# A change to a kernel

A Trainium2 kernel in raw Bass. Each change is traced through the code before it is run; then its result is given, and at the end why.

## The inputs

From the reference program:

~~~python
D_MODEL = 1024
BATCH = 1
SEQ = 256
DEPTH = 2
N_MIXERS = 2
N_CONV_LAYERS = (DEPTH + 1) // 2
N_SSD_LAYERS = DEPTH // 2
RMS_EPS = 1e-6
FFN_RESIDUAL_WEIGHT = 0.5
D_FF = 2816
SC_WIDTH = 3
SSD_EXPAND = 2
D_INNER = SSD_EXPAND * D_MODEL
SSD_HEAD_DIM = 64
SSD_HEADS = D_INNER // SSD_HEAD_DIM
SSD_GROUPS = 8
SSD_HPG = SSD_HEADS // SSD_GROUPS
D_STATE = 128
SSD_CONV_WIDTH = 4
SSD_CONV_DIM = D_INNER + 2 * SSD_GROUPS * D_STATE
SSD_IN_DIM = D_INNER + SSD_CONV_DIM + SSD_HEADS
SSD_CHUNK = 128
N_MEM = 256
XA_HEADS = 4
XA_HEAD_DIM = D_MODEL // XA_HEADS
kernel_name = "hybrid_shortconv_ssd_macaron_memxattn"
~~~

The reference program's inputs, by name, type and shape:

~~~text
x: float32 [1, 256, 1024]
mem: float32 [1, 256, 1024]
ffn_norm: float32 [2, 2, 1024]
ffn_w_gate_up: float32 [2, 2, 1024, 5632]
ffn_w_down: float32 [2, 2, 2816, 1024]
mix_norm: float32 [2, 1024]
conv_w_in: float32 [1, 1024, 3072]
conv_kernel: float32 [1, 3, 1024]
conv_w_out: float32 [1, 1024, 1024]
ssd_w_in: float32 [1, 1024, 6176]
ssd_conv_kernel: float32 [1, 4, 4096]
ssd_conv_bias: float32 [1, 4096]
ssd_dt_bias: float32 [1, 32]
ssd_a_log: float32 [1, 32]
ssd_d_skip: float32 [1, 32]
ssd_gate_norm: float32 [1, 2048]
ssd_w_out: float32 [1, 2048, 1024]
xa_norm: float32 [2, 1024]
xa_mem_norm: float32 [2, 1024]
xa_w_q: float32 [2, 1024, 1024]
xa_w_kv: float32 [2, 1024, 2048]
xa_w_o: float32 [2, 1024, 1024]
final_norm: float32 [1024]
~~~

## The kernel

This version passes the check below. Parts that the changes do not touch are left out, as marked.

~~~python
from contextlib import ExitStack
import numpy as np
import concourse.bass as bass
from concourse import mybir
F32 = mybir.dt.float32
F32R = mybir.dt.float32r
ALU = mybir.AluOpType
ACT = mybir.ActivationFunctionType
AX = mybir.AxisListType
P = 128
SEQ = 256
D_MODEL = 1024
KT = D_MODEL // P
D_FF = 2816
FT = D_FF // P
# ... lines 16 to 18 left out
GROUPS = 8
HPG = 4
HD = 64
SSD_HEADS = GROUPS * HPG
CHUNK = 128
D_INNER = SSD_HEADS * HD
# ... lines 25 to 31 stand in the diff
AHEAD = 3
N_NORMS = 11
C_GAIN = 0
C_EYE = C_GAIN + N_NORMS * KT
C_CONVK = C_EYE + P
C_SSDK = C_CONVK + KT * 3
C_SSDB = C_SSDK + 32 * 4
C_GATE = C_SSDB + 32
C_DTB = C_GATE + IT
# ... lines 41 to 54 stand in the diff
LAST_NORM = 8
def plan():
    first, uses, n, used = {}, {}, 0, [0] * 4
# ... lines 58 to 64 stand in the diff
    return first, uses, n
def trunk(nc, x_t, mem_t, small, w_gu, w_down, w_conv_in, w_conv_out, w_z, w_xbc, w_dt, w_ssd_out,
          w_q, w_k, w_v, w_o, out_t):
    first, uses, n_units = plan()
    width = []
    for _, units, w in PHASES:
        width += [w] * units
    with ExitStack() as ctx:
        def sb(name, shape, dt=F32):
            return ctx.enter_context(nc.sbuf_tensor(name, shape, dt))
        def sb_at(name, shape, dt=F32):
# ... lines 76 to 79 left out
        def sem(name):
            return ctx.enter_context(nc.semaphore(name))
        x = sb("x", [P, KT, SEQ])
        h = sb("h", [P, 2, KT, SEQ], F32R)
        h_hi, h_lo = h[:, 0], h[:, 1]
        a, a_hi_at = sb_at("a", [P, 2, FT, SEQ], F32R)
        a_hi, a_lo, a_lo_at = a[:, 0], a[:, 1], a_hi_at + 4 * FT * SEQ
        raw = sb("raw", [P, SLOTS, DOWN_W])
        w_hi, w_hi_at = zip(*(sb_at(f"w_hi{s}", [P, DOWN_W], F32R) for s in range(SLOTS)))
        w_lo, w_lo_at = zip(*(sb_at(f"w_lo{s}", [P, DOWN_W], F32R) for s in range(SLOTS)))
# ... lines 90 to 96 left out
        decay = nc.alloc_sbuf_tensor_at("decay", [P, GROUPS, 2, HPG * CHUNK], F32, offset=mark + (-mark) % 32)
# ... lines 98 to 100 left out
        def over(name, shape, dt=F32):
            t = nc.alloc_sbuf_tensor_at(name, shape, dt, offset=at[0])
            at[0] += 4 * int(np.prod(shape[1:]))
            return t
# ... lines 105 to 115 stand in the diff
        t1, t2, gate = ([t[:, i] for i in range(2)] for t in (t1_all, t2_all, gate_all))
        padded = sb("padded", [P, 4 + SEQ])
        acc = [sb(f"acc{i}", [P, SEQ]) for i in range(2)]
        corr = [sb(f"corr{i}", [P, SEQ]) for i in range(2)]
# ... lines 120 to 127 left out
        xn = sb("xn", [P, 2, GW])
        xd = sb("xd", [P, 2, GW])
        normed = [t[:, i] for t in (t1_all, t2_all, gate_all, xd) for i in range(2)]
        y_off, xs = t1
        y = [t2_all, sb("y1", [P, 2, GW])]
        sq_y, zs = sq[2], gate_all
        mem_sq, mem_ssq = acc
        var_y, rms_y = sb("var_y", [P, 2]), sb("rms_y", [P, 2])
        rms_n, rms_mem_n, var_n, root_n, sum_y, root_y = (
# ... lines 137 to 149 stand in the diff
        unit_done = sem("unit_done")
        evac = [sem(f"evac{b}") for b in range(4)]
        corr_ready, t_ready = sem("corr_ready"), sem("t_ready")
        silu_ready = sem("silu_ready")
        ahi_ready, a_ready = sem("ahi_ready"), sem("a_ready")
        x_ready = sem("x_ready")
        hhi_ready, h_ready = sem("hhi_ready"), sem("h_ready")
        sq_ready, ssq_step, mem_step = sem("sq_ready"), sem("ssq_step"), sem("mem_step")
        ss_done, rms_n_ready, spread_done, rms_ready = (sem(n) for n in ("ss_done", "rms_n_ready", "spread_done", "rms_ready"))
        consts = sem("consts")
        ones_set, pads_set = sem("ones_set"), sem("pads_set")
        dve_step, act_step, pool_step = sem("dve_step"), sem("act_step"), sem("pool_step")
        mem_hi, mem_lo = sem("mem_hi"), sem("mem_lo")
        kv_hi, k_ready = sem("kv_hi"), sem("k_ready")
# ... lines 164 to 175 stand in the diff
        y_done, yo_done, zs_ready, y_ready, ysq_ready, yn_ready = (
            sem(n) for n in ("y_done", "yo_done", "zs_ready", "y_ready", "ysq_ready", "yn_ready"))
        yt_done, yhi_ready, yt_ready = sem("yt_done"), sem("yhi_ready"), sem("yt_ready")
        out_ready, out_landed = sem("out_ready"), sem("out_landed")
        def at_least(eng, s, value):
            if isinstance(value, int) and value <= 0:
                return
            eng.wait_ge(s, value)
        def gain(b, k):
            return cst[:, C_GAIN + b * KT + k:C_GAIN + b * KT + k + 1]
        def col(c0, i):
            return cst[:, c0 + i:c0 + i + 1]
# ... lines 188 to 190 left out
        CONV_A, Q_A = FT, {0: FT + KT, 1: 3 * FT + 2 * KT}
        X_COUNT = {n: KT * i for i, n in enumerate(("down0", "conv_out", "o0", "down1", "down2", "o1", "down3"))}
        pair_first, pair_count = {}, 0
        for name, units, _ in PHASES:
# ... lines 195 to 200 stand in the diff
        def x_signal(phase, k):
            if phase in X_COUNT:
                return x_ready, X_COUNT[phase] + k + 1
            b, use = bank_use(phase, k)
# ... lines 205 to 214 stand in the diff
        @block.sync
        def _(sp):
            sp.dma_start(cst[:, 0:C_CONVK], small[:, 0:C_CONVK]).then_inc(gain_in, 16)
            def load(n, src, i=0):
                at_least(sp, lo_ready, n - SLOTS + 1 + SLOTS * i)
                sp.dma_start(raw[:, n % SLOTS, 0:width[n]], src).then_inc(landed[n % SLOTS], 16)
            def load_x(c):
                sp.dma_start(x[:, 2 * c:2 * c + 2, :], x_t[:, 2 * c:2 * c + 2, :]).then_inc(x_in[c], 16)
            def load_phase(name, w, units):
# ... lines 224 to 231 left out
                if name == "gu0":
                    sp.dma_start(cst[:, C_CONVK:C_ALL], small[:, C_CONVK:C_ALL]).then_inc(cst_in, 16)
                    sp.dma_start(mem[:, :, :], mem_t).then_inc(mem_in, 16)
# ... lines 235 to 237 left out
                else:
                    with sp.Fori(1, units // SLOTS) as i:
                        for s in range(SLOTS):
                            load(n0 + s, w[bass.ds(i * SLOTS + s, 1)].rearrange("a p n -> p (a n)"), i)
# ... lines 242 to 255 stand in the diff
            sp.wait_ge(out_landed, 16 * KT)
        @block.scalar
        def _(act):
            def copy(out, in_, scale=1.0):
                return nc.scalar.activation(out, in_, ACT.Copy, scale=scale)
            def split(n, i=0):
                if n >= n_units:
                    return
                s = n % SLOTS
                act.wait_ge(landed[s], 16 * (n // SLOTS + 1) + 16 * i)
                at_least(act, unit_done, n - SLOTS + 1 + SLOTS * i)
                copy(w_hi[s][:, 0:width[n]], raw[:, s, 0:width[n]]).then_inc(hi_ready, 1)
# ... lines 268 to 292 left out
            def corr_copy(b, k, n, i=0):
                act.wait_ge(unit_done, n + 1 + 4 * i)
                copy(corr[k % 2][:, :], bank[b][:, SEQ:]).then_inc(corr_ready, 1)
# ... lines 296 to 354 left out
            def attention(layer):
                n0 = first[f"q{layer}"]
                for s in range(24):
# ... lines 358 to 365 left out
                    for h in range(HEADS):
                        if s == 11 + 2 * h:
                            act.wait_ge(max_ready, HEADS * layer + h + 1)
                            for tt in range(2):
                                nc.scalar.activation(probs[h][:, tt, :], bank[5][:, tt * 256:tt * 256 + 256], ACT.Exp,
                                                     bias=neg_mx[:, tt:tt + 1], accum_out=tot[:, tt:tt + 1]).then_inc(exp_ready, 1)
# ... lines 372 to 394 left out
            def new_mem(layer, k):
                copy(mn_hi[:, k, :], mem[:, k, :], gain(NORM_MEM + layer, k)).then_inc(mem_hi, 1)
            def pt_part(layer, h):
                act.wait_ge(pt_done, HEADS * layer + h + 1)
                at_least(act, o_done, HEADS * layer + h)
                copy(pt_hi[:, :, :], bank[6][:, 0:512].rearrange("p (a n) -> p a n", a=2)).then_inc(pthi_ready, 1)
# ... lines 401 to 421 stand in the diff
                        nc.scalar.activation(d["e"][:, :, :], d["abs"][:, :, :], ACT.Exp, scale=-1.0).then_inc(dt_e, 1)
# ... lines 423 to 447 stand in the diff
                    if t < SSD_UNITS:
                        split(nx + t + AHEAD)
                    g = G - 4
                    if 0 <= g < GROUPS and q == 1:
                        act.wait_ge(yt_done, g + 1)
                        for u in range(2):
                            j = 2 * g + u
                            copy(a_hi[:, j, :], bank[5][:, u * SEQ:u * SEQ + SEQ], col(C_GATE, j)).then_inc(yhi_ready, 1)
# ... lines 456 to 463 left out
                    if 0 <= g < GROUPS and q == 2:
                        act.wait_ge(state_done, g + 1)
                        at_least(act, yo_done, g)
                        copy(state, bank[4][:, 0:GW]).then_inc(st_ready, 1)
                    g = G - 1
                    if 0 <= g < GROUPS:
                        if q == 1:
                            act.wait_ge(cb_done, 2 * g + 2)
                            at_least(act, state_done, g - 1)
                            copy(b_nat[g % 2], bank[6][:, 256:384]).then_inc(bn_ready, 1)
                        if q == 2:
# ... lines 475 to 485 stand in the diff
                        if q == 1:
                            at_least(act, y_ready, g)
                            nc.scalar.activation(zs[:, :, :], z[:, :, g * GW:g * GW + GW], ACT.Silu).then_inc(zs_ready, 1)
                    g = G - 3
# ... lines 490 to 521 left out
                    square(0, k)
                split(n)
            for k in range(6, KT):
                square(0, k)
# ... lines 526 to 533 stand in the diff
            ssd()
            attention(1)
            ffn(3)
        @block.vector
        def _(dve):
            chain = [0]
            def step(ins):
                chain[0] += 1
                ins.then_inc(dve_step, 1)
                dve.wait_ge(dve_step, chain[0])
            def tt(out, a, b, op=ALU.mult):
                return nc.vector.tensor_tensor(out, a, b, op)
            def stt(out, a, scalar, b, op0=ALU.mult, op1=ALU.mult):
                return nc.vector.scalar_tensor_tensor(out=out, in0=a, scalar=scalar, in1=b, op0=op0, op1=op1)
            def rest_of(lo, value, hi):
                return tt(lo, value, hi.bitcast(F32), ALU.subtract)
            def split(n, i=0):
                if n >= n_units:
                    return
                s = n % SLOTS
                dve.wait_ge(hi_ready, n + 1 + SLOTS * i)
                rest_of(w_lo[s][:, 0:width[n]], raw[:, s, 0:width[n]], w_hi[s][:, 0:width[n]]).then_inc(lo_ready, 1)
# ... lines 556 to 734 left out
                project_out(f"o{layer}", 1, 4, None)
            def mem_rest(layer, k):
                dve.wait_ge(mem_hi, KT * layer + k + 1)
                stt(mn_lo[:, k, :], mem[:, k, :], gain(NORM_MEM + layer, k), mn_hi[:, k, :].bitcast(F32),
# ... lines 739 to 750 stand in the diff
                step(stt(d["c"][:, :, :], d["u"][:, :, :], -1.0, d["e"][:, :, :], op0=ALU.add, op1=ALU.subtract))
                step(nc.vector.reciprocal(d["inv"][:, :, :], d["u"][:, :, :]))
                step(tt(d["c"][:, :, :], d["c"][:, :, :], d["inv"][:, :, :]))
                dve.wait_ge(dt_ln, 1)
# ... lines 755 to 791 stand in the diff
                    g = G - 4
                    if 0 <= g < GROUPS and q == 1:
                        dve.wait_ge(yhi_ready, 2 * g + 2)
                        for u in range(2):
                            j = 2 * g + u
                            stt(a_lo[:, j, :], bank[5][:, u * SEQ:u * SEQ + SEQ], col(C_GATE, j),
                                a_hi[:, j, :].bitcast(F32), op1=ALU.subtract).then_inc(yt_ready, 1)
# ... lines 799 to 825 left out
                    if 0 <= g < GROUPS and q == 2:
                        dve.wait_ge(xd_ready, g + 1)
                        at_least(dve, yt_done, g - 1)
                        dve.wait_ge(y_done, g + 1)
                        tt(y[g % 2][:, :, :], bank[7][:, :].rearrange("p (a n) -> p a n", a=2), xd[:, :, :], ALU.add).then_inc(y_added, 1)
                    g = G - 1
# ... lines 832 to 846 stand in the diff
                            tt(xs.rearrange("p (r n) -> p r n", r=HPG),
                               xn[:, 0, :].rearrange("p (r n) -> p r n", r=HPG), heads_over(dsd, g)).then_inc(xs_ready, 1)
                for k in range(KT):
                    dve.wait_ge(unit_done, nx + SSD_UNITS + k + 1)
                    b, use = bank_use("ssd_out", k)
                    tt(x[:, k, :], bank[b][:, k // 4 * SEQ:k // 4 * SEQ + SEQ], x[:, k, :], ALU.add).then_inc(evac[b], 1)
# ... lines 853 to 920 left out
                def step(ins, done=pool_step):
                    ins.then_inc(done, 1)
                    if done is pool_step:
                        chain[0] += 1
                        pool.wait_ge(pool_step, chain[0])
# ... lines 926 to 962 left out
        def _(pe):
            def mm(out, lhs, rhs, start, stop, check=False):
                return nc.tensor.matmul(out, lhs, rhs, start=start, stop=stop, skip_group_check=check)
            def three(out, lh, ll, rh, rl, start, stop, check=False):
                mm(out, lh, rh, start, False, check)
                mm(out, lh, rl, False, False, check)
                return mm(out, ll, rh, False, stop, check)
# ... lines 970 to 974 left out
            def unit(n, out, blocks, k0, r, start, stop, i=0, ready=None, check=False, part=None):
                s = n % SLOTS
                pe.wait_ge(lo_ready, n + 1 + SLOTS * i)
                for k in part or range(blocks):
                    if ready:
                        pe.wait_ge(ready[0], ready[1] + k0 + k + 1)
                    w = slice(k * P, k * P + P)
                    ins = three(out[:, 0:SEQ], w_hi[s][:, w], w_lo[s][:, w], r[:, 0, k0 + k, :], r[:, 1, k0 + k, :],
                                start and k == 0, stop and k == blocks - 1, check)
                if k == blocks - 1:
                    ins.then_inc(unit_done, 1)
            def pair_unit(n, out, blocks, k0, r, start, stop, i=0, ready=None, part=None):
                s = n % SLOTS
                pe.wait_ge(lo_ready, n + 1 + SLOTS * i)
                for k in part or range(blocks):
                    if ready:
                        pe.wait_ge(ready[0], ready[1] + k0 + k + 1)
                    w = slice(k * P, k * P + P)
                    ins = pairs(out, w_hi[s][:, w], w_lo[s][:, w], r[:, :, k0 + k, :], start and k == 0, stop and k == blocks - 1)
                if k == blocks - 1:
                    ins.then_inc(unit_done, 1)
# ... lines 996 to 1004 left out
            def norm_sums(b):
                at_least(pe, rms_ready, SS_INDEX[b])
                if b == "mem":
                    pe.wait_ge(mem_step, 2 * KT + 2)
                    terms = [mem_ssq]
                else:
                    pe.wait_ge(ssq_step, ADDS * (b + 1))
                    pe.wait_ge(sq_ready, KT * (b + 1))
                    terms = [ssq, sq[(KT - 1) % 3]]
                for t in range(2):
                    for i, term in enumerate(terms):
                        ins = mm(bank[4][:, 256 + 2 * t:258 + 2 * t], term[:, t * P:t * P + P], ones[:, 0:2], i == 0, i == len(terms) - 1)
                ins.then_inc(ss_done, 1)
            def norm_spread(b):
                pe.wait_ge(rms_n_ready, SS_INDEX[b] + 1)
                source = rms_mem_n if b == "mem" else rms_n
                for t in range(2):
                    ins = nc.tensor.transpose(bank[4][:, t * P:t * P + P], source[:, t:t + 1].broadcast_to((P, P)), cst[:, C_EYE:C_EYE + P])
                ins.then_inc(spread_done, 1)
            def free(phase, t, banks=4, i=0):
                b, use = bank_use(phase, t, banks)
                at_least(pe, evac[b], use + i)
                return bank[b]
# ... lines 1028 to 1077 left out
            def natural_unit(n, outs, k0, l_hi, l_lo, start, stop, ready=None):
                s = n % SLOTS
                pe.wait_ge(lo_ready, n + 1)
                for k in range(4):
                    if ready:
                        pe.wait_ge(ready[0], ready[1] + k0 + k + 1)
                    w = slice(k * 256, k * 256 + 256)
                    for t in range(2):
                        lt = slice(t * P, t * P + P)
                        ins = three(outs[t][:, 0:256], l_hi[:, k0 + k, lt], l_lo[:, k0 + k, lt], w_hi[s][:, w], w_lo[s][:, w],
                                    start and k == 0, stop and k == 3)
                ins.then_inc(unit_done, 1)
            def attention(layer):
# ... lines 1091 to 1093 left out
                for s in range(KT, 24):
                    if s < 2 * KT:
                        t = s - KT
                        unit(n0 + s, free(f"k{layer}", t), KT, 0, mn, True, True,
                             ready=(mem_lo, KT * layer) if t == 0 else None)
                    else:
                        c, u = divmod(s - 2 * KT, 2)
                        if u == 0:
                            outs = [free(f"v{layer}", 2 * c + t) for t in range(2)]
# ... lines 1103 to 1122 left out
            def output_tile(layer, t, k0, k1):
# ... lines 1124 to 1132 left out
                                k == 0, k == KT - 1)
                if k1 == KT:
                    ins.then_inc(unit_done, 1)
            def wait_v(layer, h):
# ... lines 1137 to 1189 stand in the diff
                        unit(nx + t, half(out, k), KT, 0, a, k < 4, False,
                             ready=(yt_ready, 0) if k == 0 else None, check=True)
# ... lines 1192 to 1201 stand in the diff
                        ins.then_inc(cb_done, 1)
                        nc.tensor.transpose(bank[6][:, 256:384], act_xbc[0][:, 0:P], cst[:, C_EYE:C_EYE + P]).then_inc(cb_done, 1)
                    g = G - 4
                    if 0 <= g < GROUPS and q == 0:
                        pe.wait_ge(yn_ready, 2 * g + 2)
                        pe.wait_ge(xn_ready, min(g + 3, GROUPS))
                        pe.wait_ge(xd_ready, min(g + 3, GROUPS))
# ... lines 1209 to 1214 left out
                    if 0 <= g < GROUPS and q == 1:
# ... lines 1216 to 1222 left out
                        for c in range(2):
                            for r in range(HPG):
                                mc = slice(c * 512 + r * P, c * 512 + r * P + P)
                                xc = slice(r * HD, r * HD + HD)
                                ins = mm(bank[7][:, c * GW + r * HD:c * GW + r * HD + HD], m[g % 2][:, mc], xn[:, c, xc], True, True)
                        ins.then_inc(y_done, 1)
                    if 0 <= g < GROUPS and q == 3:
                        pe.wait_ge(st_ready, g + 1)
                        mm(bank[4][:, 256:512], c_t[g % 3][:, P:2 * P], state, True, True).then_inc(yo_done, 1)
# ... lines 1232 to 1239 stand in the diff
                                ins = nc.tensor.transpose(bank[5][:, c * 256 + u * P:c * 256 + u * P + P],
                                                          act_xbc[2 + u][:, c * P:c * P + P], cst[:, C_EYE:C_EYE + P])
                        ins.then_inc(xt_done, 1)
                for k in range(KT):
                    out = bank[k] if k < 4 else free("ssd_out", k)
                    unit(nx + SSD_UNITS + k, half(out, k), KT, KT, a, False, True,
                         ready=(yt_ready, 0) if k == 0 else None, check=True)
# ... lines 1247 to 1251 left out
            for t in range(KT):
                pair_unit(first["conv_out"] + t, free("conv_out", t), KT, 0, a, True, True,
                     ready=(a_ready, CONV_A) if t == 0 else None)
# ... lines 1255 to 1262 left out
def _units(w):
    k, m = w.shape
    return w.reshape(k // P, P, m // P, P).transpose(2, 1, 0, 3).reshape(m // P, P, k)
def _halves(w, parts):
    u = _units(w)
    m, _, k = u.shape
    return u.reshape(m, P, parts, k // parts).transpose(0, 2, 1, 3).reshape(m * parts, P, k // parts)
# ... lines 1270 to 1275 stand in the diff
    return np.broadcast_to(v.reshape(1, -1), (P, v.size))
def kernel(**inputs):
    import concourse.bacc as bacc
    from concourse.bass_utils import run_bass_kernel_spmd
# ... lines 1280 to 1282 left out
    ssd_in = t["ssd_w_in"][0]
    xbc = ssd_in[:, D_INNER:D_INNER + 4096].reshape(D_MODEL, 32, P)
    order = [i for g in range(GROUPS) for i in (16 + g, 24 + g, 2 * g, 2 * g + 1)]
    ones = np.ones((P, P), np.float32)
    upper = np.triu(ones)
    gains = [t["ffn_norm"][0, 0], t["mix_norm"][0], t["xa_norm"][0], t["ffn_norm"][0, 1], t["ffn_norm"][1, 0],
             t["mix_norm"][1], t["xa_norm"][1], t["ffn_norm"][1, 1], t["final_norm"], t["xa_mem_norm"][0], t["xa_mem_norm"][1]]
    small = np.concatenate([
        *[_tiles(g) for g in gains], np.eye(P, dtype=np.float32),
        t["conv_kernel"][0].reshape(3, KT, P).transpose(2, 1, 0).reshape(P, KT * 3),
        t["ssd_conv_kernel"][0].reshape(4, 32, P)[:, order].transpose(2, 1, 0).reshape(P, 128),
# ... lines 1294 to 1300 stand in the diff
        "small": small,
        "w_gu": np.stack([_units(w) for w in gu]),
# ... lines 1303 to 1311 stand in the diff
        "w_v": np.stack([_natural(w[:, D_MODEL:]) for w in t["xa_w_kv"]]),
        "w_o": np.stack([_units(w) for w in t["xa_w_o"]]),
    }
    arrays = {k: np.ascontiguousarray(v) for k, v in arrays.items()}
# ... lines 1316 to 1321 left out
~~~

## The check

Each version is built for the chip and then run in the instruction-level simulator with its race detector on. The run must end, and the outputs must be finite and agree with the reference within bounds. A version can fail by a data race, a semaphore race, a deadlock, NaN or inf, wrong values, a read of memory that it has not written, or a refusal by the build. The simulator fills memory that was never written with NaN and refuses most reads of bytes that still belong to an earlier tile.

## Change 1, to the kernel above

~~~diff
--- before.py
+++ after.py
@@ -25,7 +25,6 @@
 IT = D_INNER // P
 GW = D_INNER // GROUPS
 EPS = 1e-6
-MASKED = -1e30
 UNIT_W = KT * P
 DOWN_W = FT // 2 * P
 SLOTS = 4
@@ -41,14 +40,14 @@
 C_ALOG = C_DTB + SSD_HEADS
 C_DSKIP = C_ALOG + SSD_HEADS
 C_TRI = C_DSKIP + SSD_HEADS
-C_MASK = C_TRI + P
-C_ALL = C_MASK + P
+C_PICK = C_TRI + P
+C_ALL = C_PICK + SSD_HEADS
 NORM_MIX0, NORM_XA0, NORM_MIX1, NORM_XA1, NORM_FINAL, NORM_MEM = 1, 2, 5, 6, 8, 9
 PHASES = [
     ("gu0", 44, UNIT_W), ("down0", 16, DOWN_W), ("conv_in", 24, UNIT_W), ("conv_out", 8, UNIT_W),
     ("q0", 8, UNIT_W), ("k0", 8, UNIT_W), ("v0", 8, UNIT_W), ("o0", 8, UNIT_W),
     ("gu1", 44, UNIT_W), ("down1", 16, DOWN_W), ("gu2", 44, UNIT_W), ("down2", 16, DOWN_W),
-    ("z", 16, UNIT_W), ("xbc", 32, UNIT_W), ("ssd_out", 16, UNIT_W),
+    ("dt", 1, UNIT_W), ("z", 16, UNIT_W), ("xbc", 32, UNIT_W), ("ssd_out", 16, UNIT_W),
     ("q1", 8, UNIT_W), ("k1", 8, UNIT_W), ("v1", 8, UNIT_W), ("o1", 8, UNIT_W),
     ("gu3", 44, UNIT_W), ("down3", 16, DOWN_W),
 ]
@@ -58,7 +57,7 @@
     for name, units, _ in PHASES:
         first[name], uses[name] = n, list(used)
         n += units
-        tiles = units // 2 if name[:4] == "down" or name == "ssd_out" else units
+        tiles = units // 2 if name[:4] == "down" or name in ("z", "ssd_out") else units if units > 1 else 0
         banks = 2 if name[:4] == "down" else 4
         for b in range(banks):
             used[b] += tiles // banks
@@ -105,11 +104,12 @@
         probs_all = nc.alloc_sbuf_tensor_at("probs", [P, HEADS, 2, N_MEM], F32, offset=at[0])
         probs = [probs_all[:, h] for h in range(HEADS)]
         m = over("m", [P, 2 * HPG * CHUNK])
-        wdt = over("wdt", [P, KT, SSD_HEADS])
+        rows = over("rows", [P, SEQ], F32R)
+        cb = over("cb", [P, SEQ])
         assert at[0] <= nc.sbuf_base
         cst = sb("cst", [P, C_ALL])
         ones = sb("ones", [P, P])
-        eye_r, mask_r = (sb(n, [P, P], F32R) for n in ("eye_r", "mask_r"))
+        pick = sb("pick", [P, SSD_HEADS], F32R)
         ssq, sq = sb("ssq", [P, SEQ]), [sb(f"sq{i}", [P, SEQ]) for i in range(3)]
         rms, rms_k, rms_mem = sb("rms", [P, SEQ]), sb("rms_k", [P, SEQ]), sb("rms_mem", [P, SEQ])
         t1_all, t2_all, gate_all = (sb(n, [P, 2, SEQ]) for n in ("t1", "t2", "gate"))
@@ -137,13 +137,14 @@
             sb(n, [P, 2]) for n in ("rms_n", "rms_mem_n", "var_n", "root_n", "sum_y", "root_y"))
         H = SSD_HEADS
         d = {n: sb("dt_" + n, [P, 2, H]) for n in ("sp", "nacum")}
-        for i, n in enumerate(("x", "abs", "e", "u", "ln", "c", "inv", "da")):
+        for i, n in enumerate(("x", "abs", "e", "u", "ln", "c", "inv")):
             c0 = UNIT_W + SEQ + i % 2 * 2 * H
             d[n] = raw[:, i // 2, c0:c0 + 2 * H].rearrange("p (c h) -> p c h", c=2)
         a_exp, e_acum, dsd, rest = (sb(n, [P, H]) for n in ("a_exp", "e_acum", "dsd", "rest"))
+        da = corr[1][:, :].rearrange("p (c h) -> p c h", c=2)
         tri = cst[:, C_TRI:C_TRI + P]
         bank = [ctx.enter_context(nc.psum_tensor(f"bank{i}", [P, 512], F32)) for i in range(8)]
-        mem_in, gain_in, cst_in, dt_in = sem("mem_in"), sem("gain_in"), sem("cst_in"), sem("dt_in")
+        mem_in, gain_in, cst_in = sem("mem_in"), sem("gain_in"), sem("cst_in")
         x_in = [sem(f"x_in{c}") for c in range(KT // 2)]
         landed = [sem(f"landed{s}") for s in range(SLOTS)]
         hi_ready, lo_ready = sem("hi_ready"), sem("lo_ready")
@@ -164,12 +165,14 @@
         s_done, max_ready, exp_ready, probs_ready = sem("s_done"), sem("max_ready"), sem("exp_ready"), sem("probs_ready")
         pt_done, pthi_ready, pt_ready = sem("pt_done"), sem("pthi_ready"), sem("pt_ready")
         o_done, ohi_ready, o_ready = sem("o_done"), sem("ohi_ready"), sem("o_ready")
-        dt_done, dt_x, dt_e, dt_u, dt_ln, dt_a = (sem(n) for n in ("dt_done", "dt_x", "dt_e", "dt_u", "dt_ln", "dt_a"))
+        dt_sum, dt_done, dt_x, dt_e, dt_u, dt_ln = (sem(n) for n in ("dt_sum", "dt_done", "dt_x", "dt_e", "dt_u", "dt_ln"))
         da_ready = sem("da_ready")
         acum_done, acum_ready, acum_exp, dsd_ready = sem("acum_done"), sem("acum_ready"), sem("acum_exp"), sem("dsd_ready")
-        l_done, decay_ready = sem("l_done"), sem("decay_ready")
-        normed_ready, conv_begun, xbc_ready, y_added = (sem(n) for n in ("normed_ready", "conv_begun", "xbc_ready", "y_added"))
-        cb_done, bn_ready, m_ready = sem("cb_done"), sem("bn_ready"), sem("m_ready")
+        row_hi, row_rest, row_lo, rows_ready = (sem(n) for n in ("row_hi", "row_rest", "row_lo", "rows_ready"))
+        l_done, diff_ready, decay_ready = sem("l_done"), sem("diff_ready"), sem("decay_ready")
+        normed_ready, nhi_ready, nh_ready = sem("normed_ready"), sem("nhi_ready"), sem("nh_ready")
+        conv_begun, xbc_ready, y_added = (sem(n) for n in ("conv_begun", "xbc_ready", "y_added"))
+        cb_done, cb_ready, bn_ready, m_ready = sem("cb_done"), sem("cb_ready"), sem("bn_ready"), sem("m_ready")
         xt_done, xn_ready, xd_ready, xs_ready = sem("xt_done"), sem("xn_ready"), sem("xd_ready"), sem("xs_ready")
         state_done, st_ready = sem("state_done"), sem("st_ready")
         yoff_ready, ysum_ready, rmsy_ready = sem("yoff_ready"), sem("ysum_ready"), sem("rmsy_ready")
@@ -195,6 +198,9 @@
             if name in X_COUNT or name[:2] == "gu":
                 pair_first[name] = pair_count
                 pair_count += KT if name in X_COUNT else units
+            if name == "down2":
+                pair_first["dt"] = pair_count
+                pair_count += 1
         OUT_NORM = {"down0": 1, "conv_out": 2, "o0": 3, "down1": 4, "down2": 5, "ssd_out": 6, "o1": 7, "down3": 8}
         SS_INDEX = {0: 0, "mem": 1, 1: 2, 2: 3, 3: 4, 4: 5, 5: 6, 6: 7, 7: 8, 8: 9}
         ADDS = KT - 2
@@ -205,10 +211,11 @@
             return evac[b], use + 1
         def a_out(k):
             return mem[:, k, :]
-        H_FIRST = [KT * (b + (b > NORM_MIX1)) for b in range(LAST_NORM)]
-        H_EXTRA = KT * (NORM_MIX1 + 1)
+        H_FIRST = [KT * b for b in range(LAST_NORM)]
+        H_NORMED = 8
+        PAIRS = GROUPS * HPG // 2
         def decays_by(s):
-            return 0 if s < 4 else min(14, (s - 3) * 14 // 12)
+            return 0 if s < 5 else min(PAIRS, s - 4 if s < 12 else 2 * s - 15)
         SSD_STEPS = 4 * (GROUPS + 3) + 2
         SSD_UNITS = 4 * GROUPS + KT
         block = ctx.enter_context(nc.Block())
@@ -242,14 +249,14 @@
             sources = {"gu": w_gu, "down": w_down, "q": w_q, "k": w_k, "v": w_v, "o": w_o}
             whole = {"conv_in": w_conv_in, "conv_out": w_conv_out, "z": w_z, "xbc": w_xbc, "ssd_out": w_ssd_out}
             for name, units, _ in PHASES:
-                if name in whole:
+                if name == "dt":
+                    load(first["dt"], w_dt[0])
+                elif name in whole:
                     load_phase(name, whole[name], units)
                 else:
                     load_phase(name, sources[name[:-1]][int(name[-1])], units)
                 if name == "ssd_out":
                     sp.dma_start(mem[:, :, :], mem_t).then_inc(mem_in, 16)
-                if name == "down1":
-                    sp.dma_start(wdt[:, :, :], w_dt).then_inc(dt_in, 16)
             for k in range(KT):
                 sp.wait_ge(out_ready, k + 1)
                 sp.dma_start(out_t[:, k, :], a_out(k)).then_inc(out_landed, 16)
@@ -401,21 +408,26 @@
             def o_part(layer, h):
                 act.wait_ge(o_done, HEADS * layer + h + 1)
                 copy(a_hi[:, 2 * h:2 * h + 2, :], bank[7][:, 0:512].rearrange("p (a n) -> p a n", a=2)).then_inc(ohi_ready, 1)
-            def decays(l):
-                g, c = l // 2, l % 2
-                act.wait_ge(l_done, l + 1)
-                for r in range(HPG):
-                    hd = g * HPG + r
-                    ins = nc.scalar.activation(decay[:, g, c, r * P:r * P + P], bank[5 + l % 2][:, r * P:r * P + P],
-                                               ACT.Exp, bias=d["nacum"][:, c, hd:hd + 1])
-                ins.then_inc(decay_ready, 1)
+            def decays(j):
+                g, r = j // 2, j % 2 * 2
+                act.wait_ge(diff_ready, j + 1)
+                pair = decay[:, g, :, r * P:r * P + 2 * P]
+                nc.scalar.activation(pair, pair, ACT.Exp).then_inc(decay_ready, 1)
+            def evict_z(c):
+                act.wait_ge(unit_done, first["z"] + 4 * c + 4)
+                for tt in range(2):
+                    b = 2 * (c % 2) + tt
+                    copy(z[:, tt, c * 512:c * 512 + 512], bank[b][:, :], rms_n[:, tt:tt + 1]).then_inc(evac[b], 1)
+            def normed_hi(k):
+                act.wait_ge(normed_ready, k + 1)
+                copy(a_hi[:, H_NORMED + k, :], normed[k]).then_inc(nhi_ready, 1)
             def ssd():
                 nz = first["z"]
+                split(first["dt"] + AHEAD)
+                corr_copy(7, 0, first["dt"])
                 lcount = 0
                 for s in range(16):
                     split(nz + s + AHEAD)
-                    if s == 1:
-                        act.wait_ge(rms_n_ready, SS_INDEX[NORM_MIX1] + 1)
                     if s == 2:
                         norm(NORM_MIX1)
                         act.wait_ge(dt_x, 1)
@@ -423,25 +435,23 @@
                         nc.scalar.activation(a_exp[:, :], cst[:, C_ALOG:C_ALOG + H], ACT.Exp).then_inc(dt_e, 1)
                         act.wait_ge(dt_u, 1)
                         nc.scalar.activation(d["ln"][:, :, :], d["u"][:, :, :], ACT.Ln).then_inc(dt_ln, 1)
-                    if s % 2:
-                        act.wait_ge(unit_done, nz + s + 1)
-                        g = s // 2
-                        for tt in range(2):
-                            b = 2 * (g % 2) + tt
-                            copy(z[:, tt, g * GW:g * GW + GW], bank[b][:, 0:GW], rms_n[:, tt:tt + 1]).then_inc(evac[b], 1)
-                    if s == 3:
+                    if s % 4 == 0 and s:
+                        evict_z(s // 4 - 1)
+                    if s == 4:
                         act.wait_ge(acum_ready, 2)
+                        copy(rows[:, :], bank[7][:, 0:SEQ]).then_inc(row_hi, 1)
                         nc.scalar.activation(e_acum[:, :], d["nacum"][:, 1, :], ACT.Exp, scale=-1.0).then_inc(acum_exp, 1)
                         nc.scalar.activation(dsd[:, :], rest[:, :], ACT.Exp).then_inc(acum_exp, 1)
-                    while lcount < decays_by(s):
+                        act.wait_ge(row_rest, 1)
+                        copy(rows[0:2 * H, :], acc[0][0:2 * H, :]).then_inc(row_lo, 1)
+                    if 5 <= s < 5 + KT:
+                        normed_hi(s - 5)
+                    while lcount < decays_by(s - 1):
                         decays(lcount)
                         lcount += 1
-                act.wait_ge(unit_done, nz + 16)
-                for k in range(KT):
-                    act.wait_ge(normed_ready, k + 1)
-                    copy(h_hi[:, k, :], normed[k]).then_inc(hhi_ready, 1)
-                for l in range(lcount, 16):
-                    decays(l)
+                evict_z(3)
+                for j in range(lcount, PAIRS):
+                    decays(j)
                 nx = first["xbc"]
                 for t in range(SSD_STEPS):
                     G, q = divmod(t, 4)
@@ -475,11 +485,16 @@
                             act.wait_ge(xt_done, g + 1)
                             at_least(act, y_done, g)
                             at_least(act, xs_ready, g)
-                            copy(xn[:, :, :], bank[5][:, :].rearrange("p (a n) -> p a n", a=2)).then_inc(xn_ready, 1)
+                            x_nat = bank[5][:, :].rearrange("p (a n) -> p a n", a=2)
+                            for r in range(HPG):
+                                hd, xc = g * HPG + r, slice(r * HD, r * HD + HD)
+                                for c in range(2):
+                                    ins = copy(xn[:, c, xc], x_nat[:, c, xc], d["sp"][:, c, hd:hd + 1])
+                            ins.then_inc(xn_ready, 1)
                             at_least(act, y_added, g)
                             for r in range(HPG):
-                                ins = copy(xd[:, :, r * HD:r * HD + HD], bank[5][:, :].rearrange("p (a n) -> p a n", a=2)[:, :, r * HD:r * HD + HD],
-                                           col(C_DSKIP, g * HPG + r))
+                                xc = slice(r * HD, r * HD + HD)
+                                ins = copy(xd[:, :, xc], x_nat[:, :, xc], col(C_DSKIP, g * HPG + r))
                             ins.then_inc(xd_ready, 1)
                     g = G - 2
                     if 0 <= g < GROUPS:
@@ -526,8 +541,7 @@
             ffn(0)
             conv()
             act.wait_ge(cst_in, 16)
-            copy(eye_r[:, :], cst[:, C_EYE:C_EYE + P]).then_inc(consts, 1)
-            copy(mask_r[:, :], cst[:, C_MASK:C_MASK + P]).then_inc(consts, 1)
+            copy(pick[:, :], cst[:, C_PICK:C_PICK + SSD_HEADS]).then_inc(consts, 1)
             attention(0)
             ffn(1)
             ffn(2)
@@ -739,12 +753,16 @@
                     op1=ALU.subtract).then_inc(mem_lo, 1)
             def heads_over(t, g):
                 return t[:, g * HPG:g * HPG + HPG].unsqueeze(2).broadcast_to((P, HPG, HD))
-            def dt_chain():
+            def normed_lo(k):
+                dve.wait_ge(nhi_ready, k + 1)
+                rest_of(a_lo[:, H_NORMED + k, :], normed[k], a_hi[:, H_NORMED + k, :]).then_inc(nh_ready, 1)
+            def dt_x_part():
                 dve.wait_ge(dt_done, 1)
                 for c in range(2):
-                    step(stt(d["x"][:, c, :], bank[7][:, c * H:c * H + H], rms_n[:, c:c + 1],
+                    step(stt(d["x"][:, c, :], bank[7][:, c * P:c * P + H], rms_n[:, c:c + 1],
                              cst[:, C_DTB:C_DTB + H], op1=ALU.add))
                 stt(d["abs"][:, :, :], d["x"][:, :, :], -1.0, d["x"][:, :, :], op1=ALU.max).then_inc(dt_x, 1)
+            def dt_chain():
                 dve.wait_ge(dt_e, 2)
                 nc.vector.tensor_scalar(d["u"][:, :, :], d["e"][:, :, :], 1.0, None, ALU.add).then_inc(dt_u, 1)
                 dve.wait_ge(dt_u, 1)
@@ -755,37 +773,59 @@
                 step(tt(d["c"][:, :, :], d["ln"][:, :, :], d["c"][:, :, :], ALU.subtract))
                 step(stt(d["sp"][:, :, :], d["x"][:, :, :], 0.0, d["c"][:, :, :], op0=ALU.max, op1=ALU.add))
                 for c in range(2):
-                    ins = stt(d["da"][:, c, :], d["sp"][:, c, :], -1.0, a_exp[:, :])
+                    ins = stt(da[:, c, :].rearrange("p (a n) -> p a n", n=H), d["sp"][:, c, :].unsqueeze(1).broadcast_to((P, P // H, H)), -1.0,
+                              a_exp[:, :].unsqueeze(1).broadcast_to((P, P // H, H)))
                 ins.then_inc(da_ready, 1)
             def acum_chain():
                 dve.wait_ge(acum_done, 1)
-                nc.vector.tensor_scalar(d["nacum"][:, :, :], bank[7][:, 64:64 + 2 * H].rearrange("p (c h) -> p c h", c=2),
+                nc.vector.tensor_scalar(d["nacum"][:, :, :], bank[7][:, 256:256 + 2 * H].rearrange("p (c h) -> p c h", c=2),
                                         -1.0, None, ALU.mult).then_inc(acum_ready, 1)
                 dve.wait_ge(acum_ready, 1)
-                tt(rest[:, :], bank[7][:, 128:128 + H], d["nacum"][:, 0, :], ALU.add).then_inc(acum_ready, 1)
+                tt(rest[:, :], bank[7][:, 256 + 2 * H:256 + 3 * H], d["nacum"][:, 0, :], ALU.add).then_inc(acum_ready, 1)
+                dve.wait_ge(row_hi, 1)
+                rest_of(acc[0][:, :], bank[7][:, 0:SEQ], rows[:, :]).then_inc(row_rest, 1)
+            def diffs(j):
+                g, r0 = j // 2, j % 2 * 2
+                dve.wait_ge(l_done, j + 1)
+                for r in range(2):
+                    hd = g * HPG + r0 + r
+                    for c in range(2):
+                        ins = nc.vector.tensor_scalar(decay[:, g, c, (r0 + r) * P:(r0 + r) * P + P],
+                                                      bank[5 + j % 2][:, (2 * r + c) * P:(2 * r + c) * P + P],
+                                                      d["nacum"][:, c, hd:hd + 1], 0.0, ALU.add, ALU.min)
+                ins.then_inc(diff_ready, 1)
             def ssd():
                 nz = first["z"]
+                split(first["dt"] + AHEAD)
+                dve.wait_ge(corr_ready, pair_first["dt"] + 1)
+                tt(acc[1][:, :], bank[7][:, 0:SEQ], corr[0][:, :], ALU.add).then_inc(dt_sum, 1)
+                lcount = 0
                 for s in range(16):
-                    split(nz + s + AHEAD)
                     if s == 1:
                         norm(NORM_MIX1)
                         dve.wait_ge(rms_n_ready, SS_INDEX[NORM_MIX1] + 1)
                     if s == 2:
+                        dt_x_part()
+                    split(nz + s + AHEAD)
+                    if s == 2:
                         dt_chain()
-                    if s == 3:
-                        acum_chain()
                         dve.wait_ge(rms_ready, SS_INDEX[NORM_MIX1] + 1)
                     if s == 4:
+                        acum_chain()
+                    if s == 5:
+                        dve.wait_ge(row_lo, 1)
+                        rest_of(rows[H:2 * H, :], acc[0][H:2 * H, :], rows[H:2 * H, :]).then_inc(rows_ready, 1)
                         dve.wait_ge(acum_exp, 2)
-                        tt(dsd[:, :], dsd[:, :], d["sp"][:, 0, :]).then_inc(dsd_ready, 1)
-                        dve.wait_ge(dsd_ready, 1)
-                    if s >= 4 and s < 12:
+                    if 4 <= s < 4 + KT:
                         k = s - 4
                         stt(normed[k], x[:, k, :], gain(NORM_MIX1, k), rms[:, :]).then_inc(normed_ready, 1)
-                dve.wait_ge(unit_done, nz + 16)
-                for k in range(KT):
-                    dve.wait_ge(hhi_ready, H_EXTRA + k + 1)
-                    rest_of(h_lo[:, k, :], normed[k], h_hi[:, k, :]).then_inc(h_ready, 1)
+                    if 5 < s <= 5 + KT:
+                        normed_lo(s - 6)
+                    while lcount < decays_by(s - 1):
+                        diffs(lcount)
+                        lcount += 1
+                for j in range(lcount, PAIRS):
+                    diffs(j)
                 nx = first["xbc"]
                 for t in range(SSD_STEPS):
                     G, q = divmod(t, 4)
@@ -832,15 +872,17 @@
                     if 0 <= g < GROUPS:
                         if q == 1:
                             dve.wait_ge(bn_ready, g + 1)
+                            at_least(dve, m_ready, 2 * g)
+                            tt(cb[:, :].rearrange("p (c n) -> p c n", c=2), bank[6][:, 0:SEQ].rearrange("p (c n) -> p c n", c=2),
+                               tri.unsqueeze(1).broadcast_to((P, 2, P))).then_inc(cb_ready, 1)
+                            dve.wait_ge(cb_ready, g + 1)
                         if q in (1, 2):
                             c = q - 1
                             dve.wait_ge(decay_ready, 2 * g + 2)
                             at_least(dve, y_done, g - 1)
-                            for r in range(HPG):
-                                hd = g * HPG + r
-                                ins = stt(m[g % 2][:, c * 512 + r * P:c * 512 + r * P + P], decay[:, g, c, r * P:r * P + P],
-                                          d["sp"][:, c, hd:hd + 1], bank[6][:, c * P:c * P + P])
-                            ins.then_inc(m_ready, 1)
+                            tt(m[g % 2][:, c * 512:c * 512 + 512].rearrange("p (r n) -> p r n", r=HPG),
+                               decay[:, g, c, :].rearrange("p (r n) -> p r n", r=HPG),
+                               cb[:, c * P:c * P + P].unsqueeze(1).broadcast_to((P, HPG, P))).then_inc(m_ready, 1)
                         if q == 2:
                             dve.wait_ge(xn_ready, g + 1)
                             at_least(dve, state_done, g)
@@ -1137,53 +1179,69 @@
                 for mt in range(2):
                     vb, use = bank_use(f"v{layer}", 2 * h + mt)
                     pe.wait_ge(evac[vb], use + 1)
-            def decays(l):
-                g, c = l // 2, l % 2
-                if l == 0:
-                    pe.wait_ge(cst_in, 16)
-                    pe.wait_ge(consts, 2)
-                at_least(pe, decay_ready, l - 1)
-                out = bank[5 + l % 2]
-                mm(out[:, :].rearrange("p (r n) -> p r n", r=HPG), eye_r[:, :], mask_r[:, :].unsqueeze(1).broadcast_to((P, HPG, CHUNK)), True, False, True)
-                for r in range(HPG):
-                    hd = g * HPG + r
-                    ins = mm(out[:, r * P:r * P + P], d["da"][:, c, hd:hd + 1].broadcast_to((P, P)), tri, False, r == HPG - 1, True)
+            def decays(j):
+                g, r0 = j // 2, j % 2 * 2
+                if j == 0:
+                    pe.wait_ge(consts, 1)
+                    pe.wait_ge(rows_ready, 1)
+                at_least(pe, diff_ready, j - 1)
+                for r in range(2):
+                    hd = g * HPG + r0 + r
+                    ins = mm(bank[5 + j % 2][:, r * SEQ:r * SEQ + SEQ], pick[:, hd:hd + 1].broadcast_to((P, P)), rows[:, :], True, True)
                 ins.then_inc(l_done, 1)
+            def wide_unit(n, outs, k0, l_hi, l_lo, start, stop, ready=None, part=range(2)):
+                s = n % SLOTS
+                pe.wait_ge(lo_ready, n + 1)
+                for k in part:
+                    if ready:
+                        pe.wait_ge(ready[0], ready[1] + k0 + k + 1)
+                    w = slice(k * 512, k * 512 + 512)
+                    for t in range(2):
+                        lt = slice(t * P, t * P + P)
+                        ins = three(outs[t][:, :], l_hi[:, k0 + k, lt], l_lo[:, k0 + k, lt], w_hi[s][:, w], w_lo[s][:, w],
+                                    start and k == 0, stop and k == 1)
+                if k == 1:
+                    ins.then_inc(unit_done, 1)
             def ssd():
-                nz = first["z"]
+                nd, nz = first["dt"], first["z"]
                 lcount = 0
+                h_now = (h_ready, H_FIRST[NORM_MIX1])
+                pair_unit(nd, bank[7], KT, 0, h, True, True, ready=h_now, part=range(KT - 1))
                 for s in range(16):
-                    c, u = divmod(s, 2)
+                    c, u = divmod(s, 4)
                     if u == 0:
                         outs = [free("z", 2 * c + t) for t in range(2)]
-                    natural_unit(nz + s, outs, 4 * u, h_hi, h_lo, u == 0, u == 1, (h_ready, H_FIRST[NORM_MIX1]) if s < 2 else None)
+                    if s == 0:
+                        wide_unit(nz, outs, 0, h_hi, h_lo, True, False, part=range(1))
+                        pair_unit(nd, bank[7], KT, 0, h, True, True, ready=h_now, part=range(KT - 1, KT))
+                        wide_unit(nz, outs, 0, h_hi, h_lo, True, False, part=range(1, 2))
+                        norm_sums(NORM_MIX1)
+                    else:
+                        wide_unit(nz + s, outs, 2 * u, h_hi, h_lo, u == 0, u == 3)
                     if s == 1:
-                        norm_sums(NORM_MIX1)
-                        pe.wait_ge(dt_in, 16)
+                        norm_spread(NORM_MIX1)
+                        pe.wait_ge(dt_sum, 1)
                         for t in range(2):
-                            lt = slice(t * P, t * P + P)
-                            for k in range(KT):
-                                for part in (h_hi, h_lo):
-                                    ins = mm(bank[7][:, t * H:t * H + H], part[:, k, lt].bitcast(F32), wdt[:, k, :],
-                                             k == 0 and part is h_hi, k == KT - 1 and part is h_lo)
+                            ins = nc.tensor.transpose(bank[7][:, t * P:t * P + P], acc[1][:, t * P:t * P + P], cst[:, C_EYE:C_EYE + P])
                         ins.then_inc(dt_done, 1)
-                    if s == 2:
-                        norm_spread(NORM_MIX1)
                     if s == 3:
                         pe.wait_ge(da_ready, 1)
                         for cc in range(2):
-                            mm(bank[7][:, 64 + cc * H:64 + cc * H + H], tri, d["da"][:, cc, :], True, True)
-                        mm(bank[7][:, 128:128 + H], ones[:, :], d["da"][:, 0, :], True, True).then_inc(acum_done, 1)
+                            mm(bank[7][:, 256 + cc * H:256 + cc * H + H], tri, da[:, cc, 0:H], True, True)
+                            mm(bank[7][:, cc * P:cc * P + P], da[:, cc, :], tri, True, True)
+                        mm(bank[7][:, 256 + 2 * H:256 + 3 * H], ones[:, :], da[:, 0, 0:H], True, True).then_inc(acum_done, 1)
                     while lcount < decays_by(s):
                         decays(lcount)
                         lcount += 1
-                for l in range(lcount, 16):
-                    decays(l)
                 nx = first["xbc"]
                 for t in range(SSD_STEPS):
                     G, q = divmod(t, 4)
                     if G < GROUPS:
-                        unit(nx + t, free("xbc", t), KT, 0, h, True, True, ready=(h_ready, H_EXTRA) if t == 0 else None)
+                        unit(nx + t, free("xbc", t), KT, H_NORMED, a, True, True,
+                             ready=(nh_ready, -H_NORMED) if t == 0 else None)
+                        if t == 0:
+                            for j in range(lcount, PAIRS):
+                                decays(j)
                     elif t < SSD_UNITS:
                         k = t - 4 * GROUPS
                         out = free("ssd_out", k) if k < 4 else bank[k % 4]
@@ -1192,10 +1250,10 @@
                     g = G - 1
                     if 0 <= g < GROUPS and q == 0:
                         pe.wait_ge(xbc_ready, 4 * g + 2)
-                        at_least(pe, m_ready, 2 * g)
+                        at_least(pe, cb_ready, g)
                         at_least(pe, bn_ready, g)
                         if g == 0:
-                            pe.wait_ge(decay_ready, 16)
+                            pe.wait_ge(diff_ready, PAIRS)
                         for c in range(2):
                             lc = slice(c * P, c * P + P)
                             ins = mm(bank[6][:, c * P:c * P + P], act_xbc[0][:, lc], c_t[g % 3][:, lc], True, True)
@@ -1232,8 +1290,6 @@
                     g = G - 1
                     if 0 <= g < GROUPS and q == 1:
                         pe.wait_ge(xbc_ready, 4 * g + 4)
-                        if g == 0:
-                            pe.wait_ge(decay_ready, 16)
                         at_least(pe, yt_ready, 2 * (g - 2))
                         for c in range(2):
                             for u in range(2):
@@ -1270,6 +1326,9 @@
 def _natural(w):
     k, m = w.shape
     return w.reshape(2, 4, P, m // 256, 256).transpose(3, 0, 2, 1, 4).reshape(m // 128, P, 1024)
+def _wide(w):
+    k, m = w.shape
+    return w.reshape(4, 2, P, m // 512, 512).transpose(3, 0, 2, 1, 4).reshape(m // 128, P, 1024)
 def _tiles(v):
     return v.reshape(-1, P).T
 def _rows(v):
@@ -1294,7 +1353,8 @@
         t["ssd_conv_bias"][0].reshape(32, P)[order].T,
         _tiles(t["ssd_gate_norm"][0]),
         _rows(t["ssd_dt_bias"][0]), _rows(t["ssd_a_log"][0]), _rows(t["ssd_d_skip"][0]),
-        upper, np.tril(np.full((P, P), MASKED, np.float32), -1)], axis=1)
+        upper, np.concatenate([np.tile(np.eye(SSD_HEADS, dtype=np.float32), (3, 1)), np.zeros((P - 3 * SSD_HEADS, SSD_HEADS), np.float32)])],
+        axis=1)
     arrays = {
         "x_t": t["x"][0].T.reshape(KT, P, SEQ).transpose(1, 0, 2),
         "mem_t": t["mem"][0].T.reshape(KT, P, N_MEM).transpose(1, 0, 2),
@@ -1303,9 +1363,9 @@
         "w_down": np.stack([_halves(w, 2) for w in t["ffn_w_down"].reshape(4, D_FF, D_MODEL)]),
         "w_conv_in": _units(conv_in),
         "w_conv_out": _units(t["conv_w_out"][0]),
-        "w_z": _natural(ssd_in[:, :D_INNER]),
+        "w_z": _wide(ssd_in[:, :D_INNER]),
         "w_xbc": _units(xbc[:, order].reshape(D_MODEL, 4096)),
-        "w_dt": ssd_in[:, D_INNER + 4096:].reshape(KT, P, SSD_HEADS).transpose(1, 0, 2),
+        "w_dt": _units(np.tile(ssd_in[:, D_INNER + 4096:], (1, P // SSD_HEADS))),
         "w_ssd_out": _halves(t["ssd_w_out"][0], 2)[[*range(0, 16, 2), *range(1, 16, 2)]],
         "w_q": np.stack([_units(w) for w in t["xa_w_q"]]),
         "w_k": np.stack([_units(w[:, :D_MODEL]) for w in t["xa_w_kv"]]),
~~~

### Trace

1. Hunks in order.
   - Constants: `MASKED` and `C_MASK` go; `C_PICK` has 32 columns. A one-unit phase `dt` is added, and `z` counts 8 tiles.
   - SBUF: `wdt` becomes `rows` and `cb`. `eye_r` and `mask_r` become `pick`, and `da` moves onto `corr[1]`.
   - Semaphores: `dt_in` and `dt_a` go. `dt_sum`, `row_*`, `rows_ready`, `diff_ready`, `nhi_ready`, `nh_ready` and `cb_ready` come.
   - `pair_first["dt"]`, `H_FIRST`, `H_NORMED = 8` and `decays_by` change.
   - SP loads `w_dt[0]` as a unit.
   - ACT: `decays`, `evict_z`, `normed_hi`, rows splitting, and `xn` scaled by `sp`.
   - DVE: `normed_lo`, `diffs`, `cb`, `m`, and a replicated `da`.
   - PE: `wide_unit`, `dt` through `pair_unit` on bank 7, transposes, and xbc reading `a`.
   - Host: `_wide`, the tiled `w_dt`, and the pick matrix.

2. Space. `rows` and `cb` take 2048 bytes where `wdt` took 1024. `probs` starts at the same offset as `m` and spans 4·2·256·4 = 8192 bytes, while `m`+`rows`+`cb` span 4096+1024+1024 = 6144, so the new end lies inside `probs`. Elsewhere 1024 bytes of `eye_r` and `mask_r` and 384 bytes of `cst` go and 128 come. The space shrinks outside the overlay.

3. Unit numbering. Units before `dt` sum to nd = 244, so nz = 245. Do slots still match? `load` and `split` both use `n % SLOTS`, and ACT's `split` waits for `16 * (n // SLOTS + 1)`, which holds for any start. Tiles for `dt` are 0, and `z` gives 2 uses per bank. `evict_z(c)` increments banks 2(c%2)+tt, twice each over c = 0..3, and `free("z", 2c+t)` maps to the same banks. `corr_ready` grows by one for `dt`, and `pair_count` adds one right after `down2`. Counts agree.

4. The dt unit. The first `pair_unit` runs k = 0..6 without an increment. `wide_unit` k=0 goes to banks 0 and 1, then k=7 of dt raises `unit_done` to nd+1, then k=1 of nz raises it to nz+1. Increments stay in unit order. Is `corr[0]` still being read for `down2` when ACT overwrites it? ACT waits for `unit_done` nd+1, whose k=7 block needs all eight `h_ready` counts, so every x tile of `down2` was already updated. DVE adds into `acc[1]`, PE waits for `dt_sum` before transposing into bank 7, and DVE waits for `dt_done`. Ordered.

5. Startup progress. PE at s=1 runs unit nz+1 (its lo was split in the previous phase), then `norm_spread` waits for `rms_n_ready`. ACT reaches `norm` at s=2 after `split(nz+5)`, which needs `unit_done` nz+2, and PE issued that unit before the spread. DVE does `norm` at s=1 with only `split(nz+3)` before it. DVE then runs `dt_x_part` before its next split, ACT answers with `dt_e`, and `da_ready` frees PE at s=3. No cycle appears. The removed ACT wait on `rms_n_ready` is covered: ACT waits for `dt_x`, which DVE raises after waiting for `rms_n_ready`, before `evict_z(0)`.

6. Cumulative rows. `mm(bank[7][:, cc*P..], da[:, cc, :], tri)` gives the cumulative sum with heads on partitions, repeated four times. ACT rounds it into `rows`, DVE puts the remainder in `acc[0]`, ACT overwrites `rows[0:64]` with the rounded remainder, and DVE turns `rows[32:64]` into the residual of that. Partitions 64..95 keep the high part. `pick` is the identity three times and then zeros, so it sums low, residual and high. Partitions 96..127 are finite and multiplied by 0. The handshakes `row_hi`, `row_rest`, `row_lo`, `rows_ready` alternate engines. Both DVE inputs start at partition 32, which meets the Trainium skill's VectorE rule on start quadrants. ACT reads bank 7 only after `acum_ready` 2, and DVE reads it again after `row_hi`, so there is no collision of the kind the Trainium skill's PSUM page describes.

7. Does PE read `tri` with no `cst_in` wait? ACT waits for `cst_in` before writing `pick`, later raises `dt_e`, DVE waits for it and raises `da_ready`, and PE waits for that. Closed.

8. Decay pipeline. PE counts are 0 at s=4, 1 at s=5, 7 at s=11, 9 at s=12, 15 at s=15. PE's `decays(8)` at s=12 needs `diff_ready` 7. DVE at s=12 issues `diffs` up to 6 (`decays_by(11)` = 7), whose `l_done` 7 came at PE s=11. DVE's `split(nz+15)` needs ACT's split, which needs `unit_done` nz+12, met at PE s=11. At s=15 `decays(14)` needs `diff_ready` 13, and `decays_by(14)` is 13. `decays(15)` follows xbc unit 0 and needs 14. That unit needs all `nh_ready`; the last is DVE s=13, fed by ACT s=12. Bank 0 was freed by `evict_z(2)` at ACT s=12. Progress holds.

9. Columns. PE writes r·256 + c·128, and DVE reads `(2 * r + c) * P`. Each value is cum[l] − cum[s] capped at 0, and ACT exponentiates the same two heads for both chunks. `decay_ready` reaches 16, and `m` waits for 2g+2.

10. `a` tiles 8..15 now hold normalised inputs. Does the gate output overwrite them early? `a_hi[:, 8]` is written for g=4 at G=8, q=1, t=33. Just before, ACT's `split(nx+36)` needs `unit_done` nx+33, past all 32 xbc units. `a_lo` follows `yhi_ready`. The ready offset −8+8+k+1 runs 1..8. Overlays on `a` stand in left-out lines, but the earlier code also filled tiles 0..15 of `a` in this phase.

11. Bank 6 and `cb`. PE rewrites columns 0..255 for g only after `cb_ready` g. DVE reads after `bn_ready` g+1, so ACT has left the bank. `cb` is rewritten after `m_ready` 2g and read after `cb_ready` g+1. Group 0 waits for `diff_ready` 16, which covers bank 5 too.

12. Algebra. `sp` moves from `m` and `dsd` into `xn`; both `m @ xn` and `xs = xn * dsd` carry it once. `xd` uses the raw `x_nat`. `tri` on partition s, column l keeps s ≤ l. `_wide` orders by 512-column block, four pairs of k tiles, matching `2 * u` and `k * 512`. Tiling `w_dt` repeats 32 heads four times, and DVE reads the first 32 after the transpose. Values agree.

13. Remaining operands. The N=512 output fills exactly one bank, `pick` and `rows` are both F32R, and `tensor_scalar` takes one pointer and one immediate. The stationary F32R broadcast with step 0 is a form the Trainium skill does not speak of; nothing printed refuses it.

14. No fault was met. The riskiest new access is xbc's source in `a` tiles 8..15, later overwritten, closed by `act.wait_ge`-style `at_least(act, unit_done, n - SLOTS + 1 + SLOTS * i)` in `split`. The forecast is a pass, with residual risk in left-out overlays.

Verdict before the run: it passes the check (chance of passing: 78 in 100).

### Result

The version passed the check. It also gave the right result on a Trainium2 chip.

## Why change 1 passed

A near version failed with a data race:

~~~text
PsumBankConflict: PSUM bank conflict (core 0): DVE READ(bank7) and the earlier Activation READ(bank7) both use PSUM bank 7, partitions 0-31, and nothing orders them: the earlier instruction is Activation instruction #728 and engine DVE is only synchronized with Activation instructions through #725.
Prior Instruction I-2090 : ACT Activation wait:S[acum_done]>=1 out=[dt.float32r@rows_53_set:[[256, 128], [1, 256]]] in=[dt.float32@bank7_set:[[512, 128], [1, 256]], 0, 1, 0] func=ActivationFunctionType.Copy  update:S[row_hi]++1
[cut]
~~~

From that version to this one:

~~~diff
--- before.py
+++ after.py
@@ -439,7 +439,6 @@
                         evict_z(s // 4 - 1)
                     if s == 4:
-                        act.wait_ge(acum_done, 1)
+                        act.wait_ge(acum_ready, 2)
                         copy(rows[:, :], bank[7][:, 0:SEQ]).then_inc(row_hi, 1)
-                        act.wait_ge(acum_ready, 2)
                         nc.scalar.activation(e_acum[:, :], d["nacum"][:, 1, :], ACT.Exp, scale=-1.0).then_inc(acum_exp, 1)
                         nc.scalar.activation(dsd[:, :], rest[:, :], ACT.Exp).then_inc(acum_exp, 1)
@@ -873,5 +872,5 @@
                     if 0 <= g < GROUPS:
                         if q == 1:
-                            dve.wait_ge(cb_done, 2 * g + 2)
+                            dve.wait_ge(bn_ready, g + 1)
                             at_least(dve, m_ready, 2 * g)
                             tt(cb[:, :].rearrange("p (c n) -> p c n", c=2), bank[6][:, 0:SEQ].rearrange("p (c n) -> p c n", c=2),
~~~

The fragile place is bank 7 at step s == 4. In `acum_chain`, DVE reads it for `d["nacum"]` and for `rest`, and ACT copies `bank[7][:, 0:SEQ]` into `rows`. The columns differ but the bank and partitions are the same. The deciding rule is in the message and also on the Trainium skill's PSUM page: two engines must not access one bank and quadrant unordered, even when both only read.

Here `act.wait_ge(acum_ready, 2)` stands before the copy. The second `acum_ready` increment sits on the `rest` instruction, DVE's last read before the copy. DVE's next read, in `rest_of(acc[0][:, :], bank[7][:, 0:SEQ], rows[:, :])`, follows `dve.wait_ge(row_hi, 1)`. The reads therefore alternate.

The near version let ACT copy after `act.wait_ge(acum_done, 1)`, which only shows that PE had finished. DVE started from the same `acum_done`. The message names Activation #728, whose printed form waits on `acum_done` and updates `row_hi`, while DVE is synchronised only through #725. The DVE instruction is not named. It is likely the `nacum` or `rest` read, since the later one waits for `row_hi`. The second hunk is not what this message reports: it makes DVE's read of bank 6 for `cb` wait for ACT's copy of `bank[6][:, 256:384]`, which the same rule asks for.

The near version on a chip: not run. This version gave the right result there.

The trace in hindsight. The forecast was right. Step 6 decided it: "ACT reads bank 7 only after `acum_ready` 2, and DVE reads it again after `row_hi`" is the order that the near version lacks.

Step 5 is false in "with only `split(nz+3)` before it". DVE's `ssd` first runs `split(first["dt"] + AHEAD)`, which is `split(nz+2)`, then waits for `corr_ready` and adds into `acc[1]`. Those need `unit_done` nz−1 and nz, both raised before `norm_sums`, so progress still holds. Step 5 is also false in "DVE then runs `dt_x_part` before its next split": at s=1 DVE runs `split(nz+4)` after `norm`, and `dt_x_part` follows at s=2. That split needs `unit_done` nz+1, also raised before `norm_sums`, so the conclusion stands.

Step 10 left the overlays on `a` to unprinted lines, and step 13 left the step-0 F32R stationary operand open. The check and the chip run settle both for this kernel. Step 14 ranked the `a` tiles as riskiest, not bank 7.

To carry over. When a change makes a second engine read a PSUM bank and quadrant that another engine is already reading, check that its wait covers that engine's last read and not merely the matmul that filled the bank, and that the other engine's next read waits in turn.
